# A change to a kernel

A Trainium2 kernel in raw Bass. Each change is traced through the code before it is run; then its result is given, and at the end why.

## The inputs

From the reference program:

~~~python
D_MODEL = 1024
BATCH = 1
SEQ = 512
DEPTH = 2
DEC_BATCH = 8
DEC_SEQ = 1
PAST_LEN = 4096
PAGE_SIZE = 128
D_MIX = 2 * D_MODEL
CONV_WIDTH = 4
CHUNK = 64
NORM_EPS = 1e-6
SSD_WIDTH = D_MIX // 2
SSD_HEAD_DIM = 64
SSD_HEADS = SSD_WIDTH // SSD_HEAD_DIM
SSD_GROUPS = 2
SSD_HPG = SSD_HEADS // SSD_GROUPS
SSD_STATE = 128
SSD_CONV_DIM = SSD_WIDTH + 2 * SSD_GROUPS * SSD_STATE
RET_WIDTH = D_MIX // 4
RET_HEADS = 4
RET_HEAD_DIM = RET_WIDTH // RET_HEADS
ROPE_BASE = 10000.0
LRU_WIDTH = D_MIX // 4
LRU_BLOCKS = 8
LRU_BLOCK_DIM = LRU_WIDTH // LRU_BLOCKS
LRU_C = 8.0
IN_WIDTH = SSD_WIDTH + SSD_CONV_DIM + SSD_HEADS + 4 * RET_WIDTH + 2 * LRU_WIDTH
PEER_KEYS = 128
PEER_EXPERTS = PEER_KEYS * PEER_KEYS
PEER_HEADS = 8
PEER_TOPK = 16
PEER_QUERY_DIM = 256
PEER_HALF = PEER_QUERY_DIM // 2
PEER_TOKEN_BLOCK = 256
kernel_name = 'hymba_ssd_retnet_rglru_peer_step'
~~~

The reference program's inputs, by name, type and shape:

~~~text
x_prompt: float32 [1, 512, 1024]
x_sample: float32 [8, 1, 1024]
state_ssd: float32 [2, 8, 16, 128, 64]
state_ssd_conv: float32 [2, 8, 3, 1536]
state_ret: float32 [2, 8, 4, 128, 128]
state_lru: float32 [2, 8, 512]
state_lru_conv: float32 [2, 8, 3, 512]
norm1_w: float32 [2, 1024]
w_in: float32 [2, 1024, 5648]
ssd_conv_w: float32 [2, 4, 1536]
ssd_conv_b: float32 [2, 1536]
ssd_dt_bias: float32 [2, 16]
ssd_a_log: float32 [2, 16]
ssd_d: float32 [2, 16]
ssd_norm_w: float32 [2, 1024]
lru_conv_w: float32 [2, 4, 512]
lru_conv_b: float32 [2, 512]
lru_wa: float32 [2, 8, 64, 64]
lru_ba: float32 [2, 512]
lru_wi: float32 [2, 8, 64, 64]
lru_bi: float32 [2, 512]
lru_lambda: float32 [2, 512]
w_out: float32 [2, 2048, 1024]
norm2_w: float32 [2, 1024]
peer_wq: float32 [2, 1024, 2048]
peer_keys: float32 [2, 8, 2, 128, 128]
peer_u: float32 [2, 16384, 1024]
peer_v: float32 [2, 16384, 1024]
final_norm_w: float32 [1024]
~~~

## The kernel

This version passes the check below. Parts that the changes do not touch are left out, as marked.

~~~python
from contextlib import ExitStack
import numpy as np
import concourse.bass as bass
from concourse import mybir
F32 = mybir.dt.float32
U32 = mybir.dt.uint32
ACT = mybir.ActivationFunctionType
ALU = mybir.AluOpType
AX = mybir.AxisListType
DEPTH, D, SEQ, NS = 2, 1024, 512, 8
T = SEQ + NS
HALF = T // 2
PAST = 4096
EPS = 1e-6
KT = D // 128
H_SSD, P_SSD, N_SSD = 16, 64, 128
H_RET, D_RET = 4, 128
KEYS, H_PEER, TOPK = 128, 8, 16
HC = 2 * H_PEER
SLOTS = H_PEER * TOPK
CH = 128
NCH = SEQ // CH
XBC, XR, KV, Q, Z, G, GATE = 0, 12, 16, 24, 28, 36, 40
NT = 44
Y_SSD, Y_RET, MIX = 16, 24, 28
UNITS = NT + 16 + 16
# ... lines 27 to 39 stand in the diff
CHEAD = 16
# ... lines 41 to 47 stand in the diff
            return ctx.enter_context(nc.sbuf_tensor(name, shape, F32))
        def sem(name):
            return ctx.enter_context(nc.semaphore(name))
        xT = sb("xT", [128, KT, T])
        hT = sb("hT", [128, KT, T])
        ring = sb("ring", [128, RING, 8, 128])
        C = sb("C", [128, NCST])
        mask = ctx.enter_context(nc.sbuf_tensor("mask", [128, 2, 128], mybir.dt.bfloat16))
# ... lines 56 to 67 left out
        PN = NT * T
        AN = PN + 11360
        AR = sb("AR", [128, AN])
        P = AR[:, 0:PN].rearrange("p (i t) -> p i t", t=T)
        top = [PN]
        def take(shape):
            n = int(np.prod(shape))
            ap = AR[:, top[0]:top[0] + n]
            top[0] += n
            assert top[0] <= AN, (top[0], AN)
            if len(shape) == 2:
                ap = ap.rearrange("p (a b) -> p a b", b=shape[1])
            if len(shape) == 3:
                ap = ap.rearrange("p (a b c) -> p a b c", b=shape[1], c=shape[2])
            return ap
# ... lines 83 to 95 left out
        S = take((H_SSD, P_SSD))
        Sr = take((H_RET, D_RET))
        top[0] = PN
# ... lines 99 to 103 left out
        top[0] = PN
# ... lines 105 to 112 left out
        R_CUM, R_NCUM, R_DT, R_TE = range(4)
        def row(i):
            return (rows_kept[0:H_SSD, i, :] if i < 4 else rows_tmp[0:H_SSD, i - 4, :])
# ... lines 116 to 128 stand in the diff
        i_f = take((HC, TOPK))
        c_top = take((H_PEER, TOPK))
        sel = take((H_PEER, TOPK)).bitcast(U32)
# ... lines 132 to 149 stand in the diff
        def halves(bank):
            return PS[:, bank:bank + 2, 0:HALF]
        def two(ap):
            return ap.rearrange("p (h t) -> p h t", h=2)
        def hs(i):
            return slice(i * HALF, (i + 1) * HALF)
        ld_x, ld_small, ld_keys = sem("ld_x"), sem("ld_small"), sem("ld_keys")
        ld_w = [sem(f"ld_w{i}") for i in range(RING)]
        w_free, pj, pj_free = sem("w_free"), sem("pj"), sem("pj_free")
# ... lines 159 to 161 left out
        conv, act_x, mixin = sem("conv"), sem("act_x"), sem("mixin")
        rot_p, rot_x = sem("rot_p"), sem("rot_x")
# ... lines 164 to 168 left out
        ck_seg, ck_exp, ck_m = sem("ck_seg"), sem("ck_exp"), sem("ck_m")
        ck_y, ck_yr, ck_ye = sem("ck_y"), sem("ck_yr"), sem("ck_ye")
        ck_st, ck_S, st_p = sem("ck_st"), sem("ck_S"), sem("st_p")
        s_t, s_tk = sem("s_t"), sem("s_tk")
        s_rm, s_bc, s_new = sem("s_rm"), sem("s_bc"), sem("s_new")
        s_y, s_ye = sem("s_y"), sem("s_ye")
        ld_s, st_s = ([sem(f"{n}_s{i}") for i in range(RING)] for n in ("ld", "st"))
        yn_y, yn_sq, yn_ss, yn_rt, yn_m = (sem(f"yn_{n}") for n in ("y", "sq", "ss", "rt", "m"))
        yn_g = sem("yn_g")
        lr_p, lr_a, lr_t = sem("lr_p"), sem("lr_a"), sem("lr_t")
# ... lines 179 to 193 stand in the diff
        def apart(eng):
            eng.sem_inc(passed, 1)
        class Order:
            def __init__(self, eng, s):
                self.eng, self.s, self.n, self.settled = eng, s, 0, 0
            def restart(self):
                assert self.settled == self.n
                apart(self.eng)
                self.eng.sem_clear(self.s)
                self.n = self.settled = 0
            def mark(self, ins):
                ins.then_inc(self.s, 1)
                self.n += 1
            def settle(self):
                self.eng.wait_ge(self.s, self.n)
                self.settled = self.n
# ... lines 210 to 231 stand in the diff
                        load_unit(g, s)
                for g in range(G_OUT + 1):
                    for s in range(RING):
                        if g == 0:
                            sp.wait_ge(w_free, freed + NT + s + 1)
                        elif g % 2:
                            sp.wait_ge(w_half, l * KT + (g // 2) * RING + s + 1)
                        else:
                            sp.wait_ge(pj, tiles + (g // 2 - 1) * RING + s + 1)
                        load_unit(G_IN + g, s)
                with sp.Fori(1, 4) as g:
# ... lines 243 to 292 stand in the diff
                pool.wait_ge(act_x, 16 * l + 16 + 1)
                pool.wait_ge(rot_x, 8 * l + 8 + 1)
                pool.wait_ge(dt_r, l + 1)
                apart(pool)
                with pool.Fori(0, NS // RING) as i:
                    for b in range(RING):
                        pool.wait_ge(st_s[b], 32 * (l * (NS // RING) + i) + 1)
# ... lines 300 to 322 left out
                pool.wait_ge(x_mid, KT * l + KT)
                apart(pool)
# ... lines 325 to 335 stand in the diff
        def _(pe):
            mm = pe.matmul
            def sums(src, bank, done, base):
                for k in range(KT):
                    pe.wait_ge(done, base + k + 1)
                    for h in range(2):
                        last = mm(PS[:, bank + h, 0:HALF], ones, src[:, k, hs(h)], start=(k == 0), stop=(k == KT - 1))
                return last
            def unit(l, g, s, b, k0, k1, src, first=True, final=True, normed=None):
                pe.wait_ge(ld_w[s], (l * (UNITS // RING) + g) * 16 + 16)
                for h in range(2):
                    for k in range(8):
                        if normed is not None and h == 0:
                            pe.wait_ge(n_h, normed + k + 1)
                        last = mm(PS[:, 2 * b + h, 0:HALF], ring[:, s, k, :], src[:, k0 + k, hs(h)],
# ... lines 351 to 357 stand in the diff
                pe.wait_ge(pj_free, tile0 + 1)
                for h in range(2):
                    for k in range(KT):
                        if h == 0:
                            pe.wait_ge(n_h, 2 * l * KT + k + 1)
                        last = mm(PS[0:H_SSD, 6 + h, 0:HALF], wd[:, k, :], hT[:, k, hs(h)], start=(k == 0), stop=(k == KT - 1))
# ... lines 364 to 506 left out
                with pe.Fori(0, 2) as g:
# ... lines 508 to 513 left out
                    for s in range(RING):
                        unit(l, NT // RING + 2 * g + 1, s, s, MIX + 8, None, P, first=False).then_inc(pj, 1)
                pe.wait_ge(pj_free, tile0 + NT + 1 + 5 + 2)
                sums(hT, 0, n_sq, (2 * l + 1) * KT).then_inc(n_ss, 1)
                with pe.Fori(0, 4) as g:
# ... lines 519 to 616 stand in the diff
                    act.wait_ge(pj, tile0 + g * RING + s + 2)
                    own.then(A(two(P[:, g * RING + s, :]), halves(2 * (s % 2)), func))
                    act.sem_inc(pj_free, 1)
                    act.sem_inc(w_free, 1)
                    act.sem_inc(done, 1)
# ... lines 622 to 705 left out
                A(two(rs), halves(4), ACT.Sqrt, bias=eps[:, 0:1], scale=1.0 / D).then_inc(yn_rt, 1)
                act.wait_ge(lr_a, 8 * l + 8)
                for i in range(4):
                    A(la[:, i, :], hT[:, i, :], ACT.Exp, scale=c8[:, 4, i:i + 1]).then_inc(lr_t, 1)
                    A(lt[:, i, :], hT[:, i, :], ACT.Tanh, scale=c8[:, 5, i:i + 1]).then_inc(lr_t, 1)
                act.wait_ge(lr_t, 9 * l + 8)
# ... lines 712 to 718 stand in the diff
                with act.Fori(0, 4) as g:
                    own.restart()
                    for s in range(RING):
                        act.wait_ge(pj, tile0 + NT + 9 + g * RING + s + 1)
                        own.then(A(two(qT[:, g * RING + s, :]), halves(2 * (s % 2)), ACT.Copy))
# ... lines 724 to 796 stand in the diff
        def _(dve):
            own = Order(dve, v_seq)
            ts, tt, stt = dve.tensor_scalar, dve.tensor_tensor, dve.scalar_tensor_tensor
            def norm(m, w_col):
                dve.wait_ge(n_rt, m + 1)
                own.then(dve.reciprocal(rs, rs))
                for k in range(KT):
                    stt(hT[:, k, :], xT[:, k, :], w_col[:, k:k + 1], rs, ALU.mult, ALU.mult).then_inc(n_h, 1)
            def log1p_of(e, s, w, acc):
# ... lines 806 to 812 left out
                own.then(stt(acc, acc, 1.0, s, ALU.add, ALU.mult))
            dve.memset(eps[:, :], EPS).then_inc(dt_q, 1)
# ... lines 815 to 821 stand in the diff
                norm(2 * l, col[:, C_N1:C_N1 + 8])
                dve.wait_ge(small_out, l + 1)
# ... lines 824 to 991 left out
                with dve.Fori(0, 2) as g:
                    own.restart()
                    for m in range(RING):
                        dve.wait_ge(pj, tile0 + NT + 1 + g * RING + m + 1)
                        X = two(xT[:, g * RING + m, :])
                        own.then(tt(X, X, halves(2 * m), ALU.add))
                        dve.sem_inc(x_mid, 1)
# ... lines 999 to 1092 stand in the diff
    import concourse.bacc as _bacc
    from concourse.bass_utils import run_bass_kernel_spmd as _run
    i = {k: np.ascontiguousarray(v) for k, v in inputs.items()}
# ... lines 1096 to 1098 left out
    ins = {"x": stream.reshape(T, KT, 128).transpose(2, 1, 0)}
    wi = i["w_in"]
    cut = lambda a, b: wi[:, :, a:b]
# ... lines 1102 to 1104 left out
    units = lambda a: a.reshape(DEPTH, -1, 8, 128, a.shape[2] // 128, 128).transpose(0, 4, 1, 3, 2, 5).reshape(DEPTH, -1, 128, 8, 128)
    out_units = units(i["w_out"]).reshape(DEPTH, 2, 4, 2, 128, 8, 128).swapaxes(2, 3).reshape(DEPTH, 16, 128, 8, 128)
# ... lines 1107 to 1114 stand in the diff
        feat(i["norm1_w"]), feat(i["norm2_w"]),
        convw.reshape(DEPTH, 4, 16, 128).transpose(0, 3, 2, 1).reshape(DEPTH, 128, 64), feat(convb),
# ... lines 1117 to 1119 left out
    cbuf = np.concatenate([i["state_ssd_conv"], i["state_lru_conv"]], axis=3)
# ... lines 1121 to 1142 left out
    cst = np.concatenate([np.cos(ang), np.sin(ang), perm, np.eye(128), mask, dm, gam, te,
                          np.tile(np.arange(128.0)[None], (128, 1)), np.ones((128, 128))], axis=1).astype(np.float32)
    ins["cst"] = np.concatenate([cst, i["final_norm_w"].reshape(KT, 128).T], axis=1)
    outs = {"y": (128, KT, T), "o_ssd_p": (DEPTH, 128, 1024), "o_ret_p": (DEPTH, 128, 512), "o_tail": (DEPTH, 128, 16, 3),
            "o_cbuf": (DEPTH, 128, 16, 3, NS), "o_lru": (DEPTH, 128, 4, 1 + NS),
            "o_ssd_s": (DEPTH, NS, 128, 1024), "o_ret_s": (DEPTH, NS, 128, 512)}
# ... lines 1149 to 1156 stand in the diff
    y = r["y"].transpose(2, 1, 0).reshape(T, D)
    tail = r["o_tail"].transpose(0, 3, 2, 1).reshape(DEPTH, 1, 3, 2048)
# ... lines 1159 to 1167 left out
~~~

## The check

Each version is built for the chip and then run in the instruction-level simulator with its race detector on. The run must end, and the outputs must be finite and agree with the reference within bounds. A version can fail by a data race, a semaphore race, a deadlock, NaN or inf, wrong values, a read of memory that it has not written, or a refusal by the build. The simulator fills memory that was never written with NaN and refuses most reads of bytes that still belong to an earlier tile.

## Change 1, to the kernel above

~~~diff
--- before.py
+++ after.py
@@ -27,13 +27,14 @@
 RING = 4
 TILES_L = 1 + NT + 8 + 16
 TT = T // 5
-NB, BT = 13, T // 13
-QUADS = BT // 4
-GRP = 4
-NG = KEYS // GRP
-EARLY = NG // 2
-TILE_PAIR = 2 * (BT // 4)
-AB = BT
+NBLK = T // TT
+NBUF = 8
+GRP = 2
+NG = SLOTS // GRP
+EXPERTS = KEYS * KEYS
+ND = 4
+STEPS = 73
+EXP_AT = 90
 C_N1, C_N2, C_CW, C_CB, C_D, C_NW, C_BA, C_BI, C_LAM, NCOL = 0, 8, 16, 80, 96, 104, 112, 116, 120, 124
 K_COS, K_SIN, K_PERM, K_ID, K_MASK, K_DM, K_GAM, K_TE, K_IOTA, K_ONE, K_FW, NCST = np.cumsum(
     [0, T, T, 128, 128, 128, 4 * CH, 4 * CH, 4, 128, 128, 8]).tolist()
@@ -41,7 +42,7 @@
 GAMMA_CH = [float((1.0 - 2.0 ** (-5 - h)) ** CH) for h in range(H_RET)]
 GAMMA = [float(1.0 - 2.0 ** (-5 - h)) for h in range(H_RET)]
 SCALE = D_RET ** -0.5
-def decoder_step(nc, x, w, wdt, keys, u_tab, v_tab, cols, heads, cbuf, h0, wblk, s_ssd, s_ret, cst, gates, early,
+def decoder_step(nc, x, w, wdt, keys, uv_tab, cols, heads, cbuf, h0, wblk, s_ssd, s_ret, cst,
                  y, o_ssd_p, o_ret_p, o_tail, o_cbuf, o_lru, o_ssd_s, o_ret_s):
     with ExitStack() as ctx:
         def sb(name, shape):
@@ -116,13 +117,8 @@
         top[0] = PN + T
         rr, la, lt = (take((4, T)) for _ in range(3))
         top[0] = 0
-        U = [take((8, GRP * 128)) for _ in range(2)]
-        gh = take((2, T))
-        gijT = take((3, T))
-        PEER = top[0]
         qT = take((HC, T))
         kT = take((HC, KEYS))
-        qs = take((HC, TT))
         s_sb = take((HC, KEYS))
         s_top = take((HC, TOPK))
         i_u = take((HC, TOPK)).bitcast(U32)
@@ -132,18 +128,19 @@
         j_u = take((2, SLOTS)).bitcast(U32)
         j_f = take((2, SLOTS))
         gsum = take((2, H_PEER))
-        gij = take((3, SLOTS))
-        oh = take((SLOTS, TOPK))
+        pick = take((2, SLOTS))
+        gate = [take((SLOTS,)) for _ in range(2)]
+        idx = [take((SLOTS,)).bitcast(U32) for _ in range(2)]
         cand = take((H_PEER, TOPK * TOPK))
-        top[0] = PEER
-        stage = [take((KEYS, BT)) for _ in range(2)]
-        Ah = take((AB, 128))
-        Bh = take((AB, 128))
-        top[0] = PEER
-        V = [take((GRP, D)) for _ in range(2)]
-        gt = [take((NB, GRP * BT)) for _ in range(2)]
-        W = [take((GRP, T)) for _ in range(2)]
-        ga = [take((GRP, T)) for _ in range(2)]
+        oh = cand.rearrange("p h (k j) -> p (h k) j", j=TOPK)
+        hx = [take((D,)) for _ in range(2)]
+        y_tok = take((D,))
+        dg = [take((TT,)) for _ in range(ND)]
+        dots = take((SLOTS,))
+        act_d = take((SLOTS,))
+        cf = take((SLOTS,))
+        row_buf = [take((2, D)) for _ in range(NBUF - 2)]
+        row_buf += [ring[:, 2 * i:2 * i + 2, :, :].rearrange("p a b c -> p a (b c)") for i in range(2)]
         PS = ctx.enter_context(nc.psum_tensor("PS", [128, 8, 512], F32))
         ident, ones = C[:, K_ID:K_ID + 128], C[:, K_ONE:K_ONE + 128]
         iota = C[:, K_IOTA:K_IOTA + 128]
@@ -179,15 +176,12 @@
         lr_q, lr_r, lr_h = sem("lr_q"), sem("lr_r"), sem("lr_h")
         states_out, small_out = sem("states_out"), sem("small_out")
         x_mid, st_small = sem("x_mid"), sem("st_small")
-        q_in, q_cp, q_s, q_sc = sem("q_in"), sem("q_cp"), sem("q_s"), sem("q_sc")
-        q_sm, q_ex, q_g = sem("q_sm"), sem("q_ex"), sem("q_g")
-        q_tp, q_tr = sem("q_tp"), sem("q_tr")
-        q_free = sem("q_free")
-        g_ab, g_mm, g_cp = sem("g_ab"), sem("g_mm"), sem("g_cp")
-        g_out = [sem("g_out0"), sem("g_out1")]
-        ld_u, ld_v, ld_g = ([sem(f"ld_{n}{i}") for i in range(2)] for n in "uvg")
-        m_h, m_gelu, m_w, m_y, m_acc = (sem(f"m_{n}") for n in ("h", "gelu", "w", "y", "acc"))
-        a_out, ld_a = [sem("a_out0"), sem("a_out1")], [sem("ld_a0"), sem("ld_a1")]
+        q_in, q_s, q_sc = sem("q_in"), sem("q_s"), sem("q_sc")
+        q_sm, q_ex, q_idx = sem("q_sm"), sem("q_ex"), sem("q_idx")
+        x_tp, x_cp = sem("x_tp"), sem("x_cp")
+        ld_row = [sem(f"ld_row{i}") for i in range(NBUF)]
+        e_dot, e_act, e_cf, e_dg, e_mm = (sem(f"e_{n}") for n in ("dot", "act", "cf", "dg", "mm"))
+        y_cp, y_tp, m_acc = sem("y_cp"), sem("y_tp"), sem("m_acc")
         st_y = sem("st_y")
         passed = sem("passed")
         v_seq, a_seq = sem("v_seq"), sem("a_seq")
@@ -210,22 +204,21 @@
             def then(self, ins):
                 self.mark(ins)
                 self.settle()
-        H0, W0, Y0, GE0, ACC0, G0 = 2 * GRP, 2 * GRP, 2 * KT, 2, KT, AB // 4
         block = ctx.enter_context(nc.Block())
         @block.sync
         def _(sp):
             sp.dma_start(xT[:, :, :], x).then_inc(ld_x, 16)
             sp.dma_start(C[:, :], cst).then_inc(ld_x, 16)
-            for s, n in ((w_free, RING), (pj_free, 2), (m_h, H0), (m_w, W0), (m_y, Y0), (m_gelu, GE0), (m_acc, ACC0),
-                         (g_mm, G0), (g_cp, 2)):
+            for s, n in ((w_free, RING), (pj_free, 2)):
                 sp.sem_inc(s, n)
-            for s in (small_out, states_out, ck_seg, ck_S, ck_ye, ck_st, ck_m, s_new, s_ye, s_bc, act_x, rot_x, q_s, q_sc, q_g, q_tp, q_tr,
-                      *st_s, *g_out, *a_out):
+            for s in (small_out, states_out, ck_seg, ck_S, ck_ye, ck_st, ck_m, s_new, s_ye, s_bc, act_x, rot_x, *st_s):
                 sp.sem_inc(s, 1)
-            with sp.Fori(0, DEPTH) as l:
+            for l in range(DEPTH):
                 def load_unit(g, s):
                     sp.dma_start(ring[:, s, :, :], w[l, g * RING + s]).then_inc(ld_w[s], 16)
                 G_IN, G_OUT, freed, tiles = NT // RING, 4, (NT + 16) * l, l * TILES_L + NT + 1
+                if l > 0:
+                    sp.wait_ge(e_mm, l * NBLK * SLOTS)
                 with sp.Fori(0, G_IN) as g:
                     for s in range(RING):
                         sp.wait_ge(w_free, freed + g * RING + s + 1)
@@ -243,50 +236,15 @@
                     for s in range(RING):
                         sp.wait_ge(w_free, freed + NT + g * RING + s + 1)
                         load_unit(g + G_IN + G_OUT, s)
-                def load_u(j, n, b):
-                    sp.wait_ge(m_h, n * GRP + H0 - GRP)
-                    sp.dma_start(U[b], u_tab[l, j]).then_inc(ld_u[b], 16)
-                def load_gates_v(j, n, b):
-                    sp.wait_ge(m_w, n * GRP + W0 - GRP)
-                    sp.dma_start(gt[b], gates[:, :, bass.ds(j * GRP * BT, GRP * BT)].rearrange("n p c -> p n c")).then_inc(ld_g[b], 16)
-                    sp.wait_ge(m_y, n * KT + Y0 - KT)
-                    sp.dma_start(V[b], v_tab[l, j]).then_inc(ld_v[b], 16)
-                n0 = l * NG
-                load_u(0, n0, 0)
-                load_u(1, n0 + 1, 1)
-                with sp.Fori(0, EARLY // 2) as i:
-                    for b in range(2):
-                        for e in range(GRP):
-                            sp.wait_ge(m_gelu, (n0 + i * 2 + b) * GRP + e + 1 + GE0)
-                            sp.dma_start(early[i * 2 + b, :, e * T:(e + 1) * T], gh[:, e % 2, :]).then_inc(a_out[e % 2], 16)
-                        load_u(i * 2 + b + 2, n0 + i * 2 + b + 2, b)
-                sp.wait_ge(g_out[0], 16 * 7 * (l + 1) + 1)
-                apart(sp)
-                sp.wait_ge(g_out[1], 16 * 6 * (l + 1) + 1)
-                apart(sp)
-                with sp.Fori(0, (NG - EARLY) // 2 - 1) as i:
-                    for b in range(2):
-                        load_gates_v(i * 2 + b + EARLY, n0 + i * 2 + b, b)
-                        load_u(i * 2 + b + EARLY + 2, n0 + i * 2 + b + EARLY + 2, b)
-                for b in range(2):
-                    load_gates_v(NG - 2 + b, n0 + NG - EARLY - 2 + b, b)
-                for b in range(2):
-                    sp.wait_ge(a_out[b], 16 * 2 * EARLY * (l + 1) + 1)
-                    apart(sp)
-                with sp.Fori(0, EARLY // 2) as i:
-                    for b in range(2):
-                        n = n0 + NG - EARLY + i * 2 + b
-                        sp.wait_ge(m_w, n * GRP + W0 - GRP)
-                        sp.dma_start(ga[b].rearrange("p e t -> p (e t)"), early[i * 2 + b]).then_inc(ld_a[b], 16)
-                        load_gates_v(i * 2 + b, n, b)
             sp.wait_ge(n_h, KT * (2 * DEPTH + 1))
             sp.dma_start(y, hT[:, :, :]).then_inc(st_y, 16)
             sp.wait_ge(st_y, 16)
         @block.gpsimd
         def _(pool):
-            with pool.Fori(0, DEPTH) as l:
-                pool.wait_ge(m_acc, l * NG * KT + ACC0)
-                apart(pool)
+            for l in range(DEPTH):
+                if l > 0:
+                    pool.wait_ge(m_acc, 2 * NBLK * l)
+                    apart(pool)
                 for dst, src in ((col[:, :], cols[l]), (head[:, :], heads[l]), (cb[:, :, :, :], cbuf[l]),
                                  (lru0[:, :, :], h0[l]), (blk[:, :, :], wblk[l]), (wd[:, :, :], wdt[l])):
                     pool.dma_start(dst, src).then_inc(ld_small, 16)
@@ -325,11 +283,18 @@
                 pool.dma_start(kT, keys[l]).then_inc(ld_keys, 16)
                 pool.wait_ge(st_small, 48 * l + 48)
                 pool.sem_inc(small_out, 1)
-                pool.wait_ge(q_in, HC * l + HC)
-                apart(pool)
-                with pool.Fori(1, 5) as t:
-                    pool.wait_ge(q_s, l * 5 + t + 1)
-                    pool.tensor_copy(qs, qT.rearrange("p h (t c) -> p h t c", c=TT)[:, :, t, :]).then_inc(q_cp, 1)
+                for t in range(NBLK):
+                    n = l * NBLK + t
+                    pool.wait_ge(q_idx, n + 1)
+                    for s in range(SLOTS):
+                        b, g = s % NBUF, n * SLOTS + s
+                        if g >= NBUF:
+                            pool.wait_ge(e_mm, g - NBUF + 1)
+                        elif s < 2:
+                            pool.wait_ge(w_free, (l + 1) * (NT + 16) + RING)
+                        pool.indirect_dma_start(
+                            row_buf[b][0:TT].rearrange("p a d -> p (a d)"), None,
+                            uv_tab, bass.IndirectOffsetOnAxis(idx[t % 2][0:TT, s:s + 1], 0)).then_inc(ld_row[b], 16)
             pool.wait_ge(st_p, 32 * DEPTH)
             pool.wait_ge(st_small, 48 * DEPTH)
         @block.tensor
@@ -351,7 +316,7 @@
                                   start=(first and k == 0), stop=(final and k == 7), skip_group_check=True)
                 return last
             pe.wait_ge(ld_x, 32)
-            with pe.Fori(0, DEPTH) as l:
+            for l in range(DEPTH):
                 tile0 = l * TILES_L
                 sums(hT, 0, n_sq, 2 * l * KT).then_inc(n_ss, 1)
                 pe.wait_ge(ld_small, 96 * l + 96)
@@ -519,98 +484,68 @@
                     for s in range(RING):
                         pe.wait_ge(pj_free, tile0 + NT + 9 + g * RING + s + 1)
                         unit(l, NT // RING + 4 + g, s, s % 2, 0, 8, hT, normed=(2 * l + 1) * KT if s == 0 else None).then_inc(pj, 1)
-                def scores(n, transposed):
-                    pe.wait_ge(q_cp, n + 1)
-                    pe.wait_ge(q_sc, n + 1)
-                    pe.wait_ge(q_tr, transposed + 1)
+                def scores(t):
+                    n = l * NBLK + t
+                    pe.wait_ge(q_sc, n)
                     for j in range(HC):
-                        last = mm(PS[0:TT, 4 + j // 4, (j % 4) * KEYS:(j % 4 + 1) * KEYS], qs[:, j, :], kT[:, j, :], start=True, stop=True)
+                        last = mm(PS[0:TT, 4 + j // 4, (j % 4) * KEYS:(j % 4 + 1) * KEYS], qT[:, j, t * TT:(t + 1) * TT], kT[:, j, :],
+                                  start=True, stop=True)
                     last.then_inc(q_s, 1)
-                def product(n, b, e):
-                    pe.wait_ge(m_gelu, n * GRP + e + GE0 - 1)
-                    for h in range(2):
-                        for k in range(KT):
-                            last = mm(PS[:, 2 * (e % 2) + h, 0:HALF], U[b][:, k, e * 128:(e + 1) * 128],
-                                      hT[:, k, hs(h)], start=(k == 0), stop=(k == KT - 1))
-                    last.then_inc(m_h, 1)
-                def products(n, b, loads):
-                    pe.wait_ge(ld_u[b], 16 * loads)
-                    for e in range(GRP):
-                        product(n, b, e)
-                def choice(t, more):
-                    n = l * 5 + t
-                    products(l * NG + t * 2, 0, l * (NG // 2) + t + 1)
-                    if more:
-                        scores(n + 1, n)
-                    products(l * NG + t * 2 + 1, 1, l * (NG // 2) + t + 1)
-                    pe.wait_ge(q_g, n + 1 + 1)
-                    if more:
-                        pe.wait_ge(q_sc, n + 2 + 1)
-                    for j in range(3):
-                        last = pe.transpose(PS[:, 4, j * TT:(j + 1) * TT], gij[0:TT, j, :], C[0:TT, K_ID:K_ID + TT])
-                    last.then_inc(q_tp, 1)
+                def token_rows(t):
+                    n = l * NBLK + t
+                    if n > 0:
+                        pe.wait_ge(x_cp, n)
+                    if n > 1:
+                        pe.wait_ge(m_acc, 2 * (n - 1))
+                    for k in range(KT):
+                        last = pe.transpose(PS[0:TT, 2 + k // 4, (k % 4) * 128:(k % 4 + 1) * 128], hT[:, k, t * TT:(t + 1) * TT], ident)
+                    last.then_inc(x_tp, 1)
+                def feature_rows(t):
+                    n = l * NBLK + t
+                    pe.wait_ge(y_cp, n + 1)
+                    if t < NBLK - 1:
+                        pe.wait_ge(x_cp, n + 2)
+                    for k in range(KT):
+                        last = pe.transpose(PS[:, 2 + k // 4, (k % 4) * TT:(k % 4 + 1) * TT], y_tok[0:TT, k * 128:(k + 1) * 128], C[0:TT, K_ID:K_ID + TT])
+                    last.then_inc(y_tp, 1)
                 pe.wait_ge(ld_keys, 16 * l + 16)
+                pe.wait_ge(q_in, HC * l + HC)
                 pe.wait_ge(pj_free, tile0 + TILES_L + 2)
-                scores(l * 5, l * 5)
-                with pe.Fori(0, 4) as t:
-                    choice(t, True)
-                choice(4, False)
-                def gate_quad(n, q):
-                    pe.wait_ge(g_cp, n + q + 1)
-                    pe.wait_ge(g_ab, (n + q) * 8 + 8)
-                    for r in range(4):
-                        s = (4 * q + r) % AB
-                        last = mm(PS[:, 5 + q % 2, r * KEYS:(r + 1) * KEYS], Bh[:, s, :], Ah[:, s, :], start=True, stop=True)
-                    last.then_inc(g_mm, 1)
-                with pe.Fori(0, NB // 4) as i:
-                    for b in range(2):
-                        pe.wait_ge(ld_u[b], 16 * (l * (NG // 2) + i + 6))
-                        for e in range(GRP):
-                            product(l * NG + i * 2 + 10 + b, b, e)
-                            for q in range(e * TILE_PAIR // GRP, (e + 1) * TILE_PAIR // GRP):
-                                gate_quad(l * NB * QUADS + (i * 2 + b) * TILE_PAIR, q)
-                for q in range(QUADS):
-                    gate_quad(l * NB * QUADS + (NB - 1) * QUADS, q)
-                pe.wait_ge(g_cp, NB * QUADS * (l + 1) + 2)
-                def results(n, b, loads):
-                    pe.wait_ge(ld_v[b], 16 * loads)
-                    pe.wait_ge(m_w, n * GRP + GRP + W0)
-                    for d in range(KT):
-                        pe.wait_ge(m_acc, n * KT + d + ACC0 - 1)
+                scores(0)
+                token_rows(0)
+                for t in range(NBLK):
+                    if t < NBLK - 1:
+                        scores(t + 1)
+                    if t > 0:
+                        feature_rows(t - 1)
+                    if t < NBLK - 1:
+                        token_rows(t + 1)
+                    for s in range(SLOTS):
+                        g = (l * NBLK + t) * SLOTS + s
+                        pe.wait_ge(e_dg, g + 1)
                         for h in range(2):
-                            for e in range(GRP):
-                                last = mm(PS[:, 4 + 2 * (d % 2) + h, 0:HALF], V[b][:, e, d * 128:(d + 1) * 128],
-                                          W[b][:, e, hs(h)], start=(e == 0), stop=(e == GRP - 1))
-                        last.then_inc(m_y, 1)
-                u0, v0, ld0 = l * NG + EARLY, l * NG, l * (NG // 2)
-                LATE = NG - EARLY
-                products(u0, 0, ld0 + EARLY // 2 + 1)
-                with pe.Fori(0, LATE // 2 - 1) as i:
-                    products(u0 + i * 2 + 1, 1, ld0 + EARLY // 2 + i + 1)
-                    results(v0 + i * 2, 0, ld0 + i + 1)
-                    products(u0 + i * 2 + 2, 0, ld0 + EARLY // 2 + i + 2)
-                    results(v0 + i * 2 + 1, 1, ld0 + i + 1)
-                products(u0 + LATE - 1, 1, ld0 + NG // 2)
-                with pe.Fori(0, EARLY // 2 + 1) as i:
-                    for b in range(2):
-                        results(v0 + LATE - 2 + i * 2 + b, b, ld0 + LATE // 2 + i)
+                            last = mm(PS[0:TT, h, :], dg[s % ND][0:TT, :], row_buf[s % NBUF][0:TT, 1, h * 512:(h + 1) * 512],
+                                      start=(s == 0), stop=(s == SLOTS - 1))
+                        last.then_inc(e_mm, 1)
+                feature_rows(NBLK - 1)
             sums(hT, 0, n_sq, 2 * DEPTH * KT).then_inc(n_ss, 1)
         @block.scalar
         def _(act):
             A = act.activation
             own = Order(act, a_seq)
-            def norm(m, ready, base):
+            def norm(m, ready, base, step):
                 for k in range(KT):
-                    act.wait_ge(ready, base + k + 1)
+                    if base + k * step > 0:
+                        act.wait_ge(ready, base + k * step)
                     A(hT[:, k, :], xT[:, k, :], ACT.Square).then_inc(n_sq, 1)
                 act.wait_ge(n_ss, m + 1)
                 A(two(rs), halves(0), ACT.Sqrt, bias=eps[:, 0:1], scale=1.0 / D).then_inc(n_rt, 1)
             act.wait_ge(ld_x, 32)
             act.wait_ge(dt_q, 1)
-            with act.Fori(0, DEPTH) as l:
+            for l in range(DEPTH):
                 own.restart()
                 tile0 = l * TILES_L
-                norm(2 * l, m_acc, l * NG * KT + ACC0 - KT)
+                norm(2 * l, m_acc, 2 * NBLK * l, 0)
                 act.wait_ge(pj, tile0 + 1)
                 A(two(dtr[0:H_SSD, :]), PS[0:H_SSD, 6:8, 0:HALF], ACT.Copy).then_inc(dt_raw, 1)
                 def take_tile(g, s, func, done):
@@ -712,7 +647,7 @@
                 A(hT[:, 0:4, :], lt, ACT.Identity, bias=C[:, K_ONE:K_ONE + 1]).then_inc(lr_t, 1)
                 act.wait_ge(lr_q, l + 1)
                 A(lt, lt, ACT.Sqrt).then_inc(lr_r, 1)
-                norm(2 * l + 1, x_mid, KT * l)
+                norm(2 * l + 1, x_mid, KT * l + 1, 1)
                 for b in range(RING):
                     act.wait_ge(st_s[b], 32 * (NS // RING) * (l + 1) + 1)
                 apart(act)
@@ -724,73 +659,53 @@
                         act.sem_inc(pj_free, 1)
                         act.sem_inc(w_free, 1)
                         act.sem_inc(q_in, 1)
-                def early_gelu(j, e):
-                    n = l * NG + j
-                    act.wait_ge(m_h, n * GRP + e + 1 + H0)
-                    act.wait_ge(a_out[e % 2], 16 * (2 * (l * EARLY + j) + e // 2) + 1)
-                    A(two(gh[:, e % 2, :]), halves(2 * (e % 2)), ACT.Gelu).then_inc(m_gelu, 1)
-                def take_scores(n):
-                    act.wait_ge(q_s, n + 1 + 1)
+                def take_scores(t):
+                    n = l * NBLK + t
+                    act.wait_ge(q_s, n + 1)
                     A(s_sb[0:TT, :, :].rearrange("p a b -> p (a b)"), PS[0:TT, 4:8, :].rearrange("p a b -> p (a b)"), ACT.Copy).then_inc(q_sc, 1)
-                def choice(t, more):
-                    n = l * 5 + t
-                    for e in range(GRP):
-                        early_gelu(t * 2, e)
-                    if more:
-                        act.wait_ge(q_free, n + 1)
-                        take_scores(n + 1)
-                    for e in range(2):
-                        early_gelu(t * 2 + 1, e)
+                def take_tokens(t):
+                    n = l * NBLK + t
+                    act.wait_ge(x_tp, n + 1)
+                    A(hx[t % 2][0:TT, :], PS[0:TT, 2:4, :].rearrange("p a b -> p (a b)"), ACT.Copy).then_inc(x_cp, 1)
+                def take_results(t):
+                    n = l * NBLK + t
+                    act.wait_ge(e_mm, (n + 1) * SLOTS)
+                    A(y_tok[0:TT, :], PS[0:TT, 0:2, :].rearrange("p a b -> p (a b)"), ACT.Copy).then_inc(y_cp, 1)
+                def gate_exps(t):
+                    n = l * NBLK + t
                     act.wait_ge(q_sm, n + 1)
-                    A(gij[0:TT, 0, :], gij[0:TT, 0, :], ACT.Exp).then_inc(q_ex, 1)
-                    for e in range(2, GRP):
-                        early_gelu(t * 2 + 1, e)
-                    act.wait_ge(q_tp, n + 1 + 1)
-                    o = gijT[:, :, 4 * TT:T] if not more else gijT.rearrange("p a (t c) -> p a t c", c=TT)[:, :, t, :]
-                    A(o, PS[:, 4, 0:3 * TT].rearrange("p (a c) -> p a c", a=3), ACT.Copy).then_inc(q_tr, 1)
-                act.wait_ge(q_in, HC * (l + 1))
-                A(qs, qT[:, :, 0:TT], ACT.Copy).then_inc(q_cp, 1)
-                take_scores(l * 5)
-                with act.Fori(0, 4) as t:
-                    choice(t, True)
-                choice(4, False)
-                def gate_quad(n, q, b):
-                    act.wait_ge(g_mm, n + q + 1 + G0)
-                    o = 4 * (q % QUADS)
-                    A(stage[b][:, :, o:o + 4].rearrange("p k t -> p t k"),
-                      PS[:, 5 + q % 2, :].rearrange("p (t k) -> p t k", k=KEYS), ACT.Copy).then_inc(g_cp, 1)
-                def store_gates(n, blk_i, b):
-                    act.wait_ge(g_cp, n + 2)
-                    act.dma_start(gates[blk_i], stage[b].rearrange("p k t -> p (k t)")).then_inc(g_out[b], 16)
-                with act.Fori(0, NB // 4) as i:
-                    for b in range(2):
-                        n = l * NB * QUADS + (i * 2 + b) * TILE_PAIR
-                        for e in range(GRP):
-                            early_gelu(i * 2 + 10 + b, e)
-                            for q in range(e * TILE_PAIR // GRP, (e + 1) * TILE_PAIR // GRP):
-                                if q == 0:
-                                    act.wait_ge(g_out[0], 16 * (7 * l + i * 2 + b) + 1)
-                                if q == QUADS:
-                                    act.wait_ge(g_out[1], 16 * (6 * l + i * 2 + b) + 1)
-                                gate_quad(n, q, q // QUADS)
-                                if q % QUADS == QUADS - 1:
-                                    store_gates(n + q + 1, (i * 2 + b) * 2 + q // QUADS, q // QUADS)
-                n = l * NB * QUADS + (NB - 1) * QUADS
-                act.wait_ge(g_out[0], 16 * (7 * l + 6) + 1)
-                for q in range(QUADS):
-                    gate_quad(n, q, 0)
-                store_gates(n + QUADS, NB - 1, 0)
-                for b in range(2):
-                    act.wait_ge(g_out[b], 16 * (7, 6)[b] * (l + 1) + 1)
-                    apart(act)
-                    act.wait_ge(a_out[b], 16 * 2 * EARLY * (l + 1) + 1)
-                    apart(act)
-                with act.Fori(0, NG - EARLY) as i:
-                    for e in range(GRP):
-                        act.wait_ge(m_h, (l * NG + EARLY + i) * GRP + e + 1 + H0)
-                        act.wait_ge(m_w, (l * NG + i) * GRP + e + W0 - 1)
-                        A(two(gh[:, e % 2, :]), halves(2 * (e % 2)), ACT.Gelu).then_inc(m_gelu, 1)
-            norm(2 * DEPTH, m_acc, DEPTH * NG * KT + ACC0 - KT)
+                    A(gate[t % 2][0:TT, :], gate[t % 2][0:TT, :], ACT.Exp).then_inc(q_ex, 1)
+                def gelus(t, i):
+                    g = (l * NBLK + t) * NG + i
+                    act.wait_ge(e_dot, (g + 1) * GRP)
+                    A(act_d[0:TT, i * GRP:(i + 1) * GRP], dots[0:TT, i * GRP:(i + 1) * GRP], ACT.Gelu).then_inc(e_act, 1)
+                def diagonals(t, i):
+                    g = (l * NBLK + t) * NG + i
+                    act.wait_ge(e_cf, g + 1)
+                    for r in range(GRP):
+                        s = i * GRP + r
+                        if g * GRP + r >= ND:
+                            act.wait_ge(e_mm, g * GRP + r - ND + 1)
+                        A(dg[s % ND][0:TT, :], C[0:TT, K_ID:K_ID + TT], ACT.Copy, scale=cf[0:TT, s:s + 1]).then_inc(e_dg, 1)
+                take_scores(0)
+                take_tokens(0)
+                gate_exps(0)
+                for t in range(NBLK):
+                    if t < NBLK - 1:
+                        take_scores(t + 1)
+                    if t > 0:
+                        take_results(t - 1)
+                    if t < NBLK - 1:
+                        take_tokens(t + 1)
+                    gelus(t, 0)
+                    for i in range(1, NG):
+                        if i == EXP_AT // GRP and t < NBLK - 1:
+                            gate_exps(t + 1)
+                        gelus(t, i)
+                        diagonals(t, i - 1)
+                    diagonals(t, NG - 1)
+                take_results(NBLK - 1)
+            norm(2 * DEPTH, m_acc, 2 * NBLK * DEPTH, 0)
             for b in range(RING):
                 act.wait_ge(st_s[b], 32 * DEPTH * (NS // RING) + 1)
         @block.vector
@@ -815,7 +730,7 @@
             dve.wait_ge(ld_x, 32)
             dve.tensor_copy(mask[:, 0, :], ident)
             dve.tensor_copy(mask[:, 1, :], C[:, K_MASK:K_MASK + CH])
-            with dve.Fori(0, DEPTH) as l:
+            for l in range(DEPTH):
                 own.restart()
                 tile0 = l * TILES_L
                 dve.wait_ge(ld_small, 96 * l + 96)
@@ -999,94 +914,99 @@
                         dve.sem_inc(pj_free, 1)
                 own.restart()
                 norm(2 * l + 1, col[:, C_N2:C_N2 + 8])
-                with dve.Fori(0, 5) as t:
-                    own.restart()
-                    n = l * 5 + t
-                    R = slice(0, TT)
-                    def top16(vals, rows, out, idx):
-                        for half in range(2):
-                            o = slice(8 * half, 8 * half + 8)
-                            for i in range(rows):
-                                own.mark(dve.max(out[R, i, o], vals[R, i, :]))
-                            own.settle()
-                            for i in range(rows):
-                                own.mark(dve.max_index(idx[R, i, o], out[R, i, o], vals[R, i, :]))
-                            own.settle()
-                            if half == 0:
-                                for i in range(rows):
-                                    own.mark(dve.match_replace(vals[R, i, :], out[R, i, o], vals[R, i, :], -3.0e38))
-                                own.settle()
-                    dve.wait_ge(q_sc, n + 1 + 1)
-                    apart(dve)
-                    top16(s_sb, HC, s_top, i_u)
-                    dve.sem_inc(q_free, 1)
-                    own.mark(dve.tensor_copy(i_f[R], i_u[R]))
-                    pair = s_top[R].rearrange("p (h c) j -> p h c j", c=2)
-                    c4 = cand[R].rearrange("p h (a b) -> p h a b", b=TOPK)
-                    shape = [TT, H_PEER, TOPK, TOPK]
-                    own.then(tt(c4, pair[:, :, 0, :].unsqueeze(3).to_broadcast(shape), pair[:, :, 1, :].unsqueeze(2).to_broadcast(shape), ALU.add))
-                    top16(cand, H_PEER, c_top, sel)
-                    sel1 = sel[R].rearrange("p h k -> p (h k)")
-                    own.mark(ts(j_u[R, 0, :], sel1, 4, None, ALU.logical_shift_right))
-                    own.mark(ts(j_u[R, 1, :], sel1, 15, None, ALU.bitwise_and))
-                    dve.wait_ge(q_tp, n + 1)
-                    own.then(tt(gij[R, 0, :].rearrange("p (h k) -> p h k", k=TOPK), c_top[R],
-                                c_top[R, :, 0:1].to_broadcast([TT, H_PEER, TOPK]), ALU.subtract))
-                    dve.sem_inc(q_sm, 1)
-                    own.then(dve.tensor_copy(j_f[R], j_u[R]))
-                    for side in range(2):
-                        own.then(tt(oh[R], C[R, K_IOTA:K_IOTA + TOPK].unsqueeze(1).to_broadcast([TT, SLOTS, TOPK]),
-                                    j_f[R, side, :].unsqueeze(2).to_broadcast([TT, SLOTS, TOPK]), ALU.is_equal))
+                own.restart()
+                R = slice(0, TT)
+                grid = [TT, H_PEER, TOPK, TOPK]
+                pair = s_top[R].rearrange("p (h c) j -> p h c j", c=2)
+                def top_part(vals, rows, out, ids, part):
+                    half, what = (0, 0, 0, 1, 1)[part], ("max", "find", "drop", "max", "find")[part]
+                    o = slice(8 * half, 8 * half + 8)
+                    for i in rows:
+                        if what == "max":
+                            own.mark(dve.max(out[R, i, o], vals[R, i, :]))
+                        elif what == "find":
+                            own.mark(dve.max_index(ids[R, i, o], out[R, i, o], vals[R, i, :]))
+                        else:
+                            own.mark(dve.match_replace(vals[R, i, :], out[R, i, o], vals[R, i, :], -3.0e38))
+                def select(side):
+                    return i_f[R].rearrange("p (h c) j -> p h c j", c=2)[:, :, side, :].unsqueeze(2).to_broadcast(grid)
+                def choose(t, step):
+                    n = l * NBLK + t
+                    own.settle()
+                    if step == 0:
+                        dve.wait_ge(q_sc, n + 1)
+                    if step < 40:
+                        top_part(s_sb, range(2 * (step % 8), 2 * (step % 8) + 2), s_top, i_u, step // 8)
+                    elif step == 40:
+                        own.mark(dve.tensor_copy(i_f[R], i_u[R]))
+                        own.mark(tt(cand[R].rearrange("p h (a b) -> p h a b", b=TOPK), pair[:, :, 0, :].unsqueeze(3).to_broadcast(grid),
+                                    pair[:, :, 1, :].unsqueeze(2).to_broadcast(grid), ALU.add))
+                    elif step < 61:
+                        i = (step - 41) % 4
+                        top_part(cand, range(2 * i, 2 * i + 2), c_top, sel, (step - 41) // 4)
+                    elif step == 61:
+                        sel1 = sel[R].rearrange("p h k -> p (h k)")
+                        own.mark(ts(j_u[R, 0, :], sel1, 4, None, ALU.logical_shift_right))
+                        own.mark(ts(j_u[R, 1, :], sel1, 15, None, ALU.bitwise_and))
+                        tt(gate[t % 2][R].rearrange("p (h k) -> p h k", k=TOPK), c_top[R],
+                           c_top[R, :, 0:1].to_broadcast([TT, H_PEER, TOPK]), ALU.subtract).then_inc(q_sm, 1)
+                    elif step == 62:
+                        own.mark(dve.tensor_copy(j_f[R], j_u[R]))
+                    elif step < 69:
+                        side, what = (step - 63) // 3, (step - 63) % 3
                         oh4 = oh[R].rearrange("p (h k) j -> p h k j", k=TOPK)
-                        own.then(tt(oh4, oh4, i_f[R].rearrange("p (h c) j -> p h c j", c=2)[:, :, side, :].unsqueeze(2).to_broadcast(shape), ALU.mult))
-                        own.then(dve.tensor_reduce(gij[R, 1 + side, :].unsqueeze(2), oh[R], AX.X, ALU.add))
-                    dve.wait_ge(q_ex, n + 1)
-                    g3 = gij[R, 0, :].rearrange("p (h k) -> p h k", k=TOPK)
-                    own.then(dve.tensor_reduce(gsum[R, 0, :].unsqueeze(2), g3, AX.X, ALU.add))
-                    own.then(dve.reciprocal(gsum[R, 1, :], gsum[R, 0, :]))
-                    tt(g3, g3, gsum[R, 1, :].unsqueeze(2).to_broadcast([TT, H_PEER, TOPK]), ALU.mult).then_inc(q_g, 1)
-                dve.wait_ge(q_tr, 5 * l + 5 + 1)
-                own.restart()
-                with dve.Fori(0, T // AB) as i:
-                    for s in range(AB):
-                        if s % 4 == 0:
-                            dve.wait_ge(g_mm, (l * (T // AB) + i) * (AB // 4) + s // 4 + 1)
-                        t = bass.ds(i * AB + s, 1)
-                        ts(Ah[:, s, :], iota, gijT[:, 1, t], gijT[:, 0, t], ALU.is_equal, ALU.mult).then_inc(g_ab, 1)
-                        ts(Bh[:, s, :], iota, gijT[:, 2, t], None, ALU.is_equal).then_inc(g_ab, 1)
-                def gating(n, b, loads, early_loads=None):
-                    dve.wait_ge(ld_g[b], 16 * loads)
-                    if early_loads is not None:
-                        dve.wait_ge(ld_a[b], 16 * early_loads)
-                    dve.wait_ge(m_y, n * KT + Y0 - KT)
-                    for e in range(GRP):
-                        if early_loads is None:
-                            dve.wait_ge(m_gelu, (n + EARLY) * GRP + e + 1 + GE0)
-                        g = gh[:, e % 2, :] if early_loads is None else ga[b][:, e, :]
-                        tt(W[b][:, e, :].rearrange("p (n c) -> p n c", c=BT), g.rearrange("p (n c) -> p n c", c=BT),
-                           gt[b][:, :, e * BT:(e + 1) * BT], ALU.mult).then_inc(m_w, 1)
-                def adding(n):
-                    for d in range(KT):
-                        dve.wait_ge(m_y, n * KT + d + 1 + Y0)
-                        X = two(xT[:, d, :])
-                        tt(X, X, halves(4 + 2 * (d % 2)), ALU.add).then_inc(m_acc, 1)
-                n0, ld0 = l * NG, l * (NG // 2)
-                LATE = NG - EARLY
-                gating(n0, 0, ld0 + 1)
-                with dve.Fori(0, LATE // 2 - 1) as i:
-                    gating(n0 + i * 2 + 1, 1, ld0 + i + 1)
-                    adding(n0 + i * 2)
-                    gating(n0 + i * 2 + 2, 0, ld0 + i + 2)
-                    adding(n0 + i * 2 + 1)
-                gating(n0 + LATE - 1, 1, ld0 + LATE // 2)
-                adding(n0 + LATE - 2)
-                with dve.Fori(0, EARLY // 2) as i:
-                    for b in range(2):
-                        n = n0 + LATE + i * 2 + b
-                        gating(n, b, ld0 + LATE // 2 + i + 1, l * (EARLY // 2) + i + 1)
-                        adding(n - 1)
-                adding(n0 + NG - 1)
-                dve.wait_ge(m_acc, KT * NG * (l + 1) + ACC0)
+                        if what == 0:
+                            own.mark(tt(oh[R], C[R, K_IOTA:K_IOTA + TOPK].unsqueeze(1).to_broadcast([TT, SLOTS, TOPK]),
+                                        j_f[R, side, :].unsqueeze(2).to_broadcast([TT, SLOTS, TOPK]), ALU.is_equal))
+                        elif what == 1:
+                            own.mark(tt(oh4, oh4, select(side), ALU.mult))
+                        else:
+                            own.mark(dve.tensor_reduce(pick[R, side, :].unsqueeze(2), oh[R], AX.X, ALU.add))
+                    elif step == 69:
+                        own.mark(ts(pick[R, 0, :], pick[R, 0, :], float(KEYS), float(l * EXPERTS), ALU.mult, ALU.add))
+                    elif step == 70:
+                        tt(idx[t % 2][R, :], pick[R, 0, :], pick[R, 1, :], ALU.add).then_inc(q_idx, 1)
+                        dve.wait_ge(q_ex, n + 1)
+                        own.mark(dve.tensor_reduce(gsum[R, 0, :].unsqueeze(2), gate[t % 2][R].rearrange("p (h k) -> p h k", k=TOPK), AX.X, ALU.add))
+                    elif step == 71:
+                        own.mark(dve.reciprocal(gsum[R, 1, :], gsum[R, 0, :]))
+                    elif step == 72:
+                        g3 = gate[t % 2][R].rearrange("p (h k) -> p h k", k=TOPK)
+                        own.mark(tt(g3, g3, gsum[R, 1, :].unsqueeze(2).to_broadcast([TT, H_PEER, TOPK]), ALU.mult))
+                def dot(t, s):
+                    g = (l * NBLK + t) * SLOTS + s
+                    dve.wait_ge(ld_row[s % NBUF], 16 * (g // NBUF + 1))
+                    u = row_buf[s % NBUF][R, 0, :]
+                    dve.tensor_tensor_reduce(u, u, hx[t % 2][R, :], 1.0, 0.0, ALU.mult, ALU.add, dots[R, s:s + 1]).then_inc(e_dot, 1)
+                def coefficients(t, i):
+                    g = (l * NBLK + t) * NG + i
+                    dve.wait_ge(e_act, g + 1)
+                    o = slice(i * GRP, (i + 1) * GRP)
+                    tt(cf[R, o], act_d[R, o], gate[t % 2][R, o], ALU.mult).then_inc(e_cf, 1)
+                def add_results(t):
+                    n = l * NBLK + t
+                    dve.wait_ge(y_tp, n + 1)
+                    for i in range(2):
+                        X = xT[:, 4 * i:4 * i + 4, t * TT:(t + 1) * TT]
+                        tt(X, X, PS[:, 2 + i, 0:4 * TT].rearrange("p (k c) -> p k c", c=TT), ALU.add).then_inc(m_acc, 1)
+                for step in range(STEPS):
+                    choose(0, step)
+                for t in range(NBLK):
+                    own.settle()
+                    dve.wait_ge(x_cp, l * NBLK + t + 1)
+                    for i in range(NG):
+                        for r in range(GRP):
+                            dot(t, i * GRP + r)
+                        if i > 0:
+                            coefficients(t, i - 1)
+                        if i == 4 and t > 0:
+                            add_results(t - 1)
+                        for step in range(max(i - 6, 0) * GRP, max(i - 5, 0) * GRP):
+                            if t < NBLK - 1 and step < STEPS:
+                                choose(t + 1, step)
+                    coefficients(t, NG - 1)
+                add_results(NBLK - 1)
+                dve.wait_ge(m_acc, 2 * NBLK * (l + 1))
             own.restart()
             norm(2 * DEPTH, C[:, K_FW:K_FW + 8])
 def kernel(**inputs):
@@ -1107,8 +1027,7 @@
     ins["w"] = np.concatenate([units(w_main), out_units, units(i["peer_wq"])], axis=1)
     ins["wdt"] = cut(2560, 2576).reshape(DEPTH, 8, 128, 16).transpose(0, 2, 1, 3)
     ins["keys"] = i["peer_keys"].reshape(DEPTH, HC, KEYS, 128).transpose(0, 3, 1, 2)
-    ins["u_tab"] = i["peer_u"].reshape(DEPTH, NG, GRP * 128, 8, 128).transpose(0, 1, 4, 3, 2)
-    ins["v_tab"] = i["peer_v"].reshape(DEPTH, NG, GRP, 128, D).transpose(0, 1, 3, 2, 4)
+    ins["uv_tab"] = np.concatenate([i["peer_u"], i["peer_v"]], axis=2).reshape(DEPTH * EXPERTS, 2 * D)
     convw = np.concatenate([i["ssd_conv_w"], i["lru_conv_w"]], axis=2)
     convb = np.concatenate([i["ssd_conv_b"], i["lru_conv_b"]], axis=1)
     ins["cols"] = np.concatenate([
@@ -1149,8 +1068,6 @@
     nc = _bacc.Bacc("TRN2", target_bir_lowering=False, num_devices=1)
     ins = {n: np.ascontiguousarray(a, dtype=np.float32) for n, a in ins.items()}
     args = {n: nc.dram_tensor(n, a.shape, F32, kind="ExternalInput").ap() for n, a in ins.items()}
-    args["gates"] = nc.dram_tensor("gates", (NB, 128, KEYS * BT), F32, kind="Internal").ap()
-    args["early"] = nc.dram_tensor("early", (EARLY, 128, GRP * T), F32, kind="Internal").ap()
     args |= {n: nc.dram_tensor(n, s, F32, kind="ExternalOutput").ap() for n, s in outs.items()}
     decoder_step(nc, **args)
     r = _run(nc, [ins], core_ids=[0]).results[0]
~~~

### Trace

1. Hunks in order.
   - Constants: `NBLK = 5`, `NBUF = 8`, `GRP = 2`, `NG = SLOTS // GRP = 64`, `ND = 4`, `STEPS = 73`, `EXP_AT = 90`.
   - Signature: one `uv_tab`; `gates` and `early` go.
   - AR layout: `pick`, `gate[2]`, `idx[2]`, `oh` over `cand`, `hx`, `y_tok`, `dg`, `dots`, `act_d`, `cf`, and eight `row_buf`, two of them in `ring`.
   - Semaphores: `q_idx`, `x_tp`, `x_cp`, `ld_row`, `e_*`, `y_cp`, `y_tp`; fewer presets.
   - sync: static layer loop and an `e_mm` wait; the U, V and gate loads go.
   - gpsimd: 128 gathers per block.
   - PE: `scores` in banks 4-7, `token_rows` and `feature_rows` in 2-3, the accumulation in 0-1.
   - ACT: `take_*`, `gate_exps`, `gelus`, `diagonals`; `norm` gets a step.
   - DVE: `choose` in 73 steps, interleaved with `dot` and `coefficients`.
   - Host: `uv_tab` of 32768 rows of 2048 floats.

2. Space, in floats: qT 8320, kT 10368, s_sb 12416, s_top/i_u/i_f 13184, c_top/sel 13440, j_u/j_f 13952, gsum 13968, pick 14224, gate 14480, idx 14736, cand 16784, hx 18832, y_tok 19856, dg 20272, dots/act_d/cf 20656, six row buffers 32944. AN is 22880 + 11360 = 34240, so the assertion in `take` holds with 1296 to spare.

3. Do layer 1 gathers hit ring slots that still hold query weights? `elif s < 2` is reached only while g < 8. In layer 1 the gather waits `q_idx >= n + 1`. That increment follows `q_sc`, then `q_s`, which the last score matmul raises after every `unit` on PE; the Trainium skill's PSUM page says matmuls start and complete in program order. The ring reads are therefore over. In layer 0, `w_free` must reach 60 + 4; 44 tile copies, 16 query copies and the preset 4 give exactly 64.

4. Reload of `ring` for layer 1: `sp.wait_ge(e_mm, l * NBLK * SLOTS)` is 640, which is the full layer 0 count. DVE's writes of `u` precede `e_cf`, `e_dg` and `e_mm`. That closes both users of the last two row buffers.

5. ACT's `norm` bases. For l = 0, `m_acc` base 0 skips the wait; for l = 1 it is 10, and `add_results` gives 2 × 5 = 10. The `x_mid` base KT*l + 1 + k runs 1..8 in layer 0. All reachable.

6. Index buffers. `idx[(t+1)%2]` is rewritten in block t. Its readers are the gathers of block t-1, and DVE has waited `ld_row` for each of these, up to its full count. Two blocks alternate without overlap. `gate[(t+1)%2]` was last read by DVE's own `coefficients(t-1, 63)`, issued earlier and covered by the `own.settle()` at the start of step 61, which waits for later DVE instructions.

7. `choose` arithmetic. Steps 0-39 are five parts of 8 row pairs; 41-60 five parts of 4 row pairs; 61 shifts and raises `q_sm`; 63-68 two sides of three operations; 69-70 form l*16384 + 128*i + j; 70 also waits `q_ex`; 71 and 72 normalise. Each begins with `own.settle()`, so reads follow completed writes inside the chain. `oh` shares bytes with `cand`, whose last reader is step 60, settled by then.

8. Opening of layer 0. PE runs `scores(0)`, `token_rows(0)`. ACT runs `take_scores(0)`, `take_tokens(0)`, then `gate_exps(0)` waiting `q_sm >= 1`. DVE runs `choose(0, 0..72)` without dots: step 61 makes `q_sm` 1, step 70 makes `q_idx` 1 and waits `q_ex >= 1`, which ACT supplies. No cycle here. PE then does `scores(1)` with `q_sc >= 1`, and `token_rows(1)` with `x_cp >= 1`; ACT takes both. `s_sb` is overwritten only after `q_sm`, past its last read.

9. Block t = 0 in steady state, trips 0, 1, 2. DVE at i = 0 does dots 0, 1, so `e_dot` = 2; ACT's `gelus(0, 0)` waits 2. At i = 1 DVE does dots 2, 3, then waits `e_act >= 1`, available. ACT at i = 1 waits `e_dot >= 4`, then `diagonals(0, 0)` waits `e_cf >= 1`, available. PE consumes slots 0 and 1 after `e_dg`. Gather 8 waits `e_mm >= 1`, and dots 8, 9 belong to i = 4; matmuls by then cover slots to about 5. This chain advances.

10. Where does each engine place block 1's exponentials? DVE runs `range(max(i - 6, 0) * GRP, max(i - 5, 0) * GRP)`: i = 6 gives steps 0, 1; i = 36 gives 60, 61, so `q_sm` becomes 2; i = 41 gives 70, 71. ACT runs `if i == EXP_AT // GRP`, so at i = 45.

11. Does DVE's wait at i = 41 need something beyond it? Step 70 for t + 1 = 1 has n = 1, so `dve.wait_ge(q_ex, n + 1)` needs 2. `q_ex` has no preset and holds 1 from `gate_exps(0)`. When DVE reaches this wait, it has issued dots for i = 0..41, so `e_dot` = 84.

12. ACT at that time: `gelus(0, 41)` waits (41 + 1) * 2 = 84 and passes. `diagonals(0, 40)` waits `e_cf >= 41`; DVE ran `coefficients(0, 40)` before the choose steps at i = 41, so that passes too. Next is i = 42, not 45: `gelus(0, 42)` waits `e_dot >= 86`. Only DVE's dots at i = 42 raise this, and they stand after step 70 in DVE's program.

13. Could another instruction break the cycle? `e_dot` is incremented only in `dot`, on DVE. `q_ex` is incremented only in `gate_exps`, on ACT, whose second call is after `gelus(0, 44)`. Both queues are in order (strict FIFO for both engines on the Trainium skill's TensorE page), and a wait in the stream is not passed. PE then stops for lack of `e_dg`, and pool for lack of `e_mm`. The cycle holds with every DMA complete, on every schedule.

14. Remaining places. `feature_rows(t-1)` on PE comes before the block's slots and waits `y_cp`, supplied by `take_results(t-1)` before ACT's gelus. Its `x_cp >= n + 2` for block t is raised in `take_tokens(t)`, earlier in ACT's order. `own.restart()` at the layer's end finds n settled by the `own.settle()` at t = 4. The gather's destination is 104 rows of 2048 floats, matching `uv_tab`'s row width. `tensor_tensor_reduce` takes SBUF operands starting at partition 0. The staging of the stored states lies in left-out lines and is not judged.

15. Weighing: no fault is found ahead of block 0 of layer 0, and the wait cycle there is certain: DVE at step 70 of `choose(1, ...)` wants `q_ex` 2, ACT at `gelus(0, 42)` wants `e_dot` 86 while it stands at 84. The forecast is a hang in the first token block.

Verdict before the run: it deadlocks (chance of passing: 3 in 100).

### Result

The version deadlocked.

~~~text
DeadlockException: Deadlock detected!
simulate(): machine quiescent with 53 timeline(s) still parked — deadlock:
  core 0 I-13428: parked on SemWait { wait: SyncWait { sync_type: semaphore, id: 190, ant_name: Some("e_dot"), wait_mode: sem_ge_imm, wait_value: Some(86), wait_reg: None }, receive_overhead_ns: 8 }
  core 0 I-20248: parked on SemWait { wait: SyncWait { sync_type: semaphore, id: 178, ant_name: Some("q_ex"), wait_mode: sem_ge_imm, wait_value: Some(2), wait_reg: None }, receive_overhead_ns: 7 }
  core 0 I-206: parked on SemWait { wait: SyncWait { sync_type: semaphore, id: 194, ant_name: Some("e_mm"), wait_mode: sem_ge_imm, wait_value: Some(640), wait_reg: None }, receive_overhead_ns: 0 }
[cut]
~~~

## Trying a fix

Steps 10 to 13 found this cycle: `q_ex` 2 against `e_dot` 86; the message is cut. The exponentials belong at ACT's i = 36 to 42. The same slip recurs: `token_rows(2)` needs `m_acc` 2, but `add_results(0)` follows DVE's `e_act` waits, which ACT reaches only after `take_tokens(2)`.

~~~diff
--- before.py
+++ after.py
@@ -35,5 +35,5 @@
 ND = 4
 STEPS = 73
-EXP_AT = 90
+EXP_AT = 78
 C_N1, C_N2, C_CW, C_CB, C_D, C_NW, C_BA, C_BI, C_LAM, NCOL = 0, 8, 16, 80, 96, 104, 112, 116, 120, 124
 K_COS, K_SIN, K_PERM, K_ID, K_MASK, K_DM, K_GAM, K_TE, K_IOTA, K_ONE, K_FW, NCST = np.cumsum(
@@ -1000,5 +1000,5 @@
                         if i > 0:
                             coefficients(t, i - 1)
-                        if i == 4 and t > 0:
+                        if i == 0 and t > 0:
                             add_results(t - 1)
                         for step in range(max(i - 6, 0) * GRP, max(i - 5, 0) * GRP):
~~~

At i = 39 `q_sm` needs only the gelus through 35, and `q_ex` rises before ACT wants `e_dot` 86. In block 1, `add_results` at i = 0 needs only `y_tp`, from the finished block 0, so `m_acc` releases `token_rows(2)` before any coefficient. Counts and space stay unchanged. The remaining risk is a race, a wrong value or a refused gather that the deadlock hid, possibly in left-out lines; passing looks more likely than not. Chance of passing: 76 in 100.

The patched version passed the check.

The pass confirms that both edits together end the deadlock without a reported race or wrong value. The `add_results` hunk was not tested alone, and the patched version was not run on a chip. The patch cures the fault. Dots 2 to 9, which stood before `add_results`, now follow it. By the code, moving `token_rows` and `take_tokens` later in their loops could break the second cycle as well.

## Why change 1 failed

The rule comes from the code: on in-order engines, a wait must not depend on an increment that can come only after that wait is passed. For work interleaved into another loop, both ends therefore need a trip at which neither engine is already held by the other.

Before the change, no gelu that ACT ran ahead of a trip's exponentials needed anything that DVE did after its `q_ex` wait of that trip: `early_gelu` waits `m_h` from PE and `a_out` from DMA, and PE waits for that trip's `q_g` only after both of the trip's `products` calls. DVE could stand at `q_ex` while ACT went on to the exponentials.

The second rule concerns a PSUM bank that is used again. The engine that frees it must be able to do so before any wait that the new use has to release. `token_rows(t + 1)` needs banks 2 and 3 emptied by `add_results(t - 1)`, so the emptying has to precede `coefficients(t, 0)`, or the new use has to come later.

The Trainium skill's TensorE page gives ACT and DVE strict FIFO queues, so a chip would hang too.

The trace in hindsight. The forecast was right, by the real cause. Steps 10 to 13 decided it, and the message shows both waits. Step 14 left a gap: it cleared `feature_rows` and its `x_cp` wait but did not follow `take_tokens(t + 1)` in block 1 through `token_rows(2)` to `add_results(0)`. That second cycle never showed in a run of its own; the patched version removes it in the same patch. In step 3, the 44 tile copies rest partly on left-out lines.

To carry over. When work for the next block is interleaved into the current block's loop on several in-order engines, compare the trip at which each engine waits with the trip at which its partner increments, and repeat this for block 1, where waits on the previous block first apply.
